# A change to a kernel

A Trainium2 kernel in raw Bass. Each change is traced through the code before it is run; then its result is given, and at the end why.

## The inputs

From the reference program:

~~~python
D_MODEL = 1024
BATCH = 1
SEQ = 1024
DEPTH = 2
DEC_BATCH = 8
DEC_SEQ = 4
PAST_LEN = 512
PAGE_SIZE = 128
HEAD_DIM = 128
N_MIXERS = 2
DIL_GROUPS = ((128, 1), (512, 4), (2048, 16))
N_GROUPS = len(DIL_GROUPS)
HEADS_PER_GROUP = 4
N_HEADS_A = N_GROUPS * HEADS_PER_GROUP
WIDTH_A_QKV = N_HEADS_A * HEAD_DIM
WIDTH_A_OUT = HEADS_PER_GROUP * HEAD_DIM
N_MEM = 256
MEM_HEADS = 4
WIDTH_MEM = MEM_HEADS * HEAD_DIM
N_HEADS_B = 8
WIDTH_B = N_HEADS_B * HEAD_DIM
CONV_W = 4
CHUNK = 64
BRANCH_A = WIDTH_A_OUT + WIDTH_MEM
BRANCH_B = WIDTH_B + WIDTH_MEM
IN_A = 3 * WIDTH_A_QKV + WIDTH_MEM + BRANCH_A
IN_B = 3 * WIDTH_B + 2 * N_HEADS_B + WIDTH_MEM + BRANCH_B
N_LAYERS_A = (DEPTH + 1) // 2
N_LAYERS_B = DEPTH // 2
N_BUCKETS = 32
MAX_EXACT = N_BUCKETS // 2
MAX_DIST = 2048
EPS = 1e-6
NEG = -1e30
SCALE = HEAD_DIM ** -0.5
kernel_name = 'dilated_swa_gated_delta_hybrid_step'
_drawn_inputs = setup_inputs
def setup_inputs(seed: int = 0) -> dict:
    key = jax.random.key(seed)
    ks = iter(jax.random.split(key, 32))
    def nrm(shape, scale):
        return jax.random.normal(next(ks), shape, jnp.float32) * scale
    def win(g):
        return (N_LAYERS_A, DEC_BATCH, min(DIL_GROUPS[g][0], PAST_LEN), HEADS_PER_GROUP, HEAD_DIM)
    mem_shape = (DEPTH, DEC_BATCH, N_MEM, MEM_HEADS, HEAD_DIM)
    dt = jnp.exp(jax.random.uniform(next(ks), (N_LAYERS_B, N_HEADS_B), jnp.float32,
                                    math.log(1e-3), math.log(1e-1)))
    return {
        'x_prompt': nrm((BATCH, SEQ, D_MODEL), 1.0),
        'x_sample': nrm((DEC_BATCH, DEC_SEQ, D_MODEL), 1.0),
        'cache_win_k0': nrm(win(0), 1.0),
        'cache_win_v0': nrm(win(0), 1.0),
        'cache_win_k1': nrm(win(1), 1.0),
        'cache_win_v1': nrm(win(1), 1.0),
        'cache_win_k2': nrm(win(2), 1.0),
        'cache_win_v2': nrm(win(2), 1.0),
        'state_conv': nrm((N_LAYERS_B, DEC_BATCH, CONV_W - 1, 3 * WIDTH_B), 1.0),
        'state_delta': nrm((N_LAYERS_B, DEC_BATCH, N_HEADS_B, HEAD_DIM, HEAD_DIM), 0.1),
        'cache_mem_k': nrm(mem_shape, 1.0),
        'cache_mem_v': nrm(mem_shape, 1.0),
        'mem_prompt': nrm((BATCH, N_MEM, D_MODEL), 1.0),
        'norm_w': 1.0 + nrm((DEPTH, D_MODEL), 0.02),
        'final_norm_w': 1.0 + nrm((D_MODEL,), 0.02),
        'rel_bias': nrm((N_BUCKETS, N_HEADS_A), 0.5),
        'w_in_a': nrm((N_LAYERS_A, D_MODEL, IN_A), D_MODEL ** -0.5),
        'w_out_a': nrm((N_LAYERS_A, BRANCH_A, D_MODEL), BRANCH_A ** -0.5),
        'w_in_b': nrm((N_LAYERS_B, D_MODEL, IN_B), D_MODEL ** -0.5),
        'conv_w': nrm((N_LAYERS_B, CONV_W, 3 * WIDTH_B), CONV_W ** -0.5),
        'a_log': jnp.log(jax.random.uniform(next(ks), (N_LAYERS_B, N_HEADS_B), jnp.float32, 1.0, 16.0)),
        'dt_bias': jnp.log(jnp.expm1(dt)),
        'o_norm_w': 1.0 + nrm((N_LAYERS_B, HEAD_DIM), 0.02),
        'w_out_b': nrm((N_LAYERS_B, BRANCH_B, D_MODEL), BRANCH_B ** -0.5),
        'w_mem_kv': nrm((DEPTH, D_MODEL, 2 * WIDTH_MEM), D_MODEL ** -0.5),
    }
def setup_inputs(seed=0):
    import zlib
    import numpy as np
    out = dict(_drawn_inputs(seed))
    spreads = {}
    factors = {}
    for name, (base, spread) in spreads.items():
        noise = np.random.default_rng([zlib.crc32(name.encode()), seed]).standard_normal(out[name].shape)
        drawn = base * np.exp(spread * noise) if base else spread * noise
        out[name] = jnp.asarray(drawn.astype(out[name].dtype))
    for name, factor in factors.items():
        out[name] = (out[name] * factor).astype(out[name].dtype)
    return out
~~~

## The kernel

This version passes the check below. Parts that the changes do not touch are left out, as marked.

~~~python
import math
from contextlib import ExitStack
import numpy as np
import concourse.bass as bass
from concourse import mybir
from concourse.alu_op_type import AluOpType as ALU
F32 = mybir.dt.float32
ACT = mybir.ActivationFunctionType
AX = mybir.AxisListType.X
P = 128
D = 1024
KD = D // P
SEQ = 1024
NT = SEQ // P
NB, DT = 8, 4
NS = NB * DT
TOK = SEQ + NS
E = 128
H = 4
# ... lines 20 to 22 left out
HB = 8
WB = HB * E
NMEM = 256
CW = 4
NBUCKET = 32
EPS = 1e-6
NEG = -1e30
SCALE = E ** -0.5
OW = E + 2
PART = TOK // 3
TAIL = SEQ - 2 * PART
RING = 4
# ... lines 35 to 45 left out
def shape_constants():
# ... lines 47 to 65 left out
    mats = [np.eye(P), j <= i, np.ones((P, P)),
# ... lines 67 to 76 left out
    mats = np.stack([np.asarray(m, np.float32) for m in mats], 1)
# ... lines 78 to 81 left out
(M_SCUM, M_SONE, M_SGE, M_SGT, M_SBLK, M_HSEL) = range(M_LEV + LEVELS, M_LEV + LEVELS + 6)
NMATS = M_HSEL + 1
def after(eng, sem, value):
    if not isinstance(value, int) or value > 0:
        eng.wait_ge(sem, value)
class Chain:
    def __init__(self, nc, eng, name):
        self.eng, self.sem, self.n = eng, nc.alloc_semaphore(name), 0
    def __call__(self, ins):
        self.n += 1
        ins.then_inc(self.sem, 1)
        self.eng.wait_ge(self.sem, self.n)
class Ring:
    def __init__(self, nc, tile, block_of):
        self.slots, self.block_of, self.begun = tile, block_of, 0
        self.loaded = [nc.alloc_semaphore(f"weights_loaded{i}") for i in range(RING)]
        self.used = nc.alloc_semaphore("weights_used")
    def load(self, sp, end):
        for b in range(self.begun, end):
            after(sp, self.used, b - RING + 1)
            sp.dma_start(self.slots[:, b % RING, :, :],
                         self.block_of(b).rearrange("(k p) c -> p k c", p=P)).then_inc(self.loaded[b % RING], 16)
        self.begun = max(self.begun, end)
    def wait(self, pe, b):
        pe.wait_ge(self.loaded[b % RING], 16 * (b // RING + 1))
def build(nc, ins, outs):
    (x_prompt, x_sample, ck0, cv0, ck1, cv1, ck2, cv2, state_conv, state_delta, cmk, cmv, mem_prompt,
     norm_w, final_w, rel_bias, w_in_a, w_out_a, w_in_b, conv_w, a_log, dt_bias, o_norm_w, w_out_b,
     w_mem, c_toep, c_samp, c_mats) = ins
# ... lines 111 to 120 left out
    at = [0]
    def take(*shape, rows=P):
        n = int(np.prod(shape))
        v = sb[0:rows, at[0]:at[0] + n]
        at[0] += n
        assert at[0] <= size, at
        if len(shape) == 2:
            v = v.rearrange("p (a b) -> p a b", b=shape[1])
        elif len(shape) == 3:
            v = v.rearrange("p (a b c) -> p a b c", b=shape[1], c=shape[2])
        return v
    mats = take(NMATS, P)
    mat = lambda m: mats[:, m, :]
    ident = mat(M_ID)
    hT_at = at[0]
    hT = take(KD, TOK)
    brT = take(12, TOK)
    NMB = 8
# ... lines 139 to 165 left out
    ring = Ring(nc, take(RING, KD, P), weight_block)
    mkT = take(2 * H, NMEM)
    mv = take(4, H * E)
# ... lines 169 to 172 left out
    bias_s = take(6, P)
    stat = take(64)
    epsc = take(1)
    rbase = at[0]
    bank = [nc.alloc_psum_tensor(f"bank{i}", [P, 512], F32) for i in range(8)]
    copies = nc.alloc_semaphore("copies")
    stored = {n: nc.alloc_semaphore(f"stored_{n}") for n in (
        "mem", "kv", "new_rows", "x1", "state", "conv", "sample_states0", "sample_states1", "y0", "y1")}
    w_out_in = [nc.alloc_semaphore(f"w_out_in{l}") for l in range(2)]
    phase_sems = []
    def sem(name):
        phase_sems.append(nc.alloc_semaphore(name))
        return phase_sems[-1]
    def phase_over():
        nc.clear_and_free_semaphores(list(phase_sems))
        phase_sems.clear()
        nc.all_engine_barrier()
    at[0] = rbase
# ... lines 191 to 194 left out
    b2 = take(H, P)
    ocomb = take(NT, P)
    wcomb = take(4, 3 * NT)
    og = [brT[:, 8 + g, 0:NT * OW].rearrange("p (a b) -> p a b", b=OW) for g in range(3)]
    ow = brT[:, 11, 0:NT * OW].rearrange("p (a b) -> p a b", b=OW)
    tabs_in = brT[0:33, 4:8, :].rearrange("p a b -> p (a b)")
    c_tp, c_sp = tabs_in[:, 0:9 * P], tabs_in[:, 9 * P:33 * P]
    relx = brT[0:33, 8, 0:12]
    memT = take(KD, 2, P)
    vT_m = take(2, NMEM)
# ... lines 205 to 324 stand in the diff
        pool.wait_ge(b2_set, 1)
        pool.wait_ge(tab_copied, 16)
        pool.dma_start(b01[:, :, :], bass.AP(toep.tensor, P - 1, [[3 * P - 1, P], [P * 3 * P, 2 * H], [1, 256]])
                       ).then_inc(tab_in, 16)
        for r in range(2):
# ... lines 330 to 344 stand in the diff
        @block.tensor
# ... lines 346 to 403 stand in the diff
    def permuted(v, g, u):
        if g != 1:
            return v[:, u * P:(u + 1) * P]
        o = 512 * (u // 4) + u % 4
        return v[:, o:o + 4 * P - 3:4]
    wide = lambda g, u: g == 3 or (g == 0 and u > 0) or (g == 1 and u >= 4)
    kprev = lambda g, u: u - 1 if g == 0 else u - 4
    m1_ev, m1_tr, m1_tev = (sem(f"mem1_{n}") for n in ("read", "turned", "turned_read"))
    (pj_done, pj_read, sc_done, sc_read, mx_done, p_done, p_norm, t_done, t_read, pv_done, o_read,
     og_out, og_in, comb_w, comb_e, comb_o) = (sem(n) for n in (
# ... lines 414 to 419 left out
    PARTS = [(j, k) for j in range(1, 9) for k in range(KD)]
# ... lines 421 to 425 left out
    def ended_beside(g, u):
        return [j for j, k in parts_beside(g, u) if k == KD - 1]
    with nc.Block() as block:
        @block.sync
        def _(sp):
            ring.load(sp, B0 + 6)
            for s in range(NSTAGE):
                h, g = s // 4, s % 4
                e0 = EBASE[g] + 56 * h
                if g < 3:
                    sp.wait_ge(t_read, e0 + (6, 6, 8)[g])
                    for src, dst in ((ktok, (pk0, pk1, pk2)[g]), (vtok, (pv0, pv1, pv2)[g])):
                        d = dst[0, 0, :, h, :]
                        if g == 0:
                            sp.dma_start(d, src[:, NT - 1, :]).then_inc(kv_out, 16)
                        elif g == 1:
                            sp.dma_start(d.rearrange("(i r) e -> i r e", r=4), src[:, 4:8, :]).then_inc(kv_out, 16)
                        else:
                            for r in range(2):
                                sp.dma_start(d.rearrange("(i a r) e -> r i a e", a=8, r=2)[r],
                                             src[64 * r:64 * r + 64, :, :]).then_inc(kv_out, 16)
# ... lines 447 to 472 left out
        def _(pe):
            def piece(s, j, ks=range(KD)):
                i, part_ = j // 3, j % 3
                b = 3 * s + i
                if ks[0] == 0:
                    if part_ == 0:
                        ring.wait(pe, B0 + b)
# ... lines 480 to 483 left out
                if ks[-1] == KD - 1:
                    m.then_inc(pj_done if part_ < 2 else ring.used, 1)
# ... lines 486 to 489 left out
            def mem_block(b):
                ring.wait(pe, BM + b)
                after(pe, m1_ev, b - 1)
                for k in range(KD):
                    m = nc.tensor.matmul(bank[b % 2][:, 0:NMEM], ring.slots[:, (BM + b) % RING, k, :], memT[:, k, :, :],
                                         start=k == 0, stop=k == KD - 1)
                m.then_inc(ring.used, 1)
            def mem_turn(b):
                pe.wait_ge(m1_ev, b + 1)
                after(pe, m1_tev, b)
                src = mkT[:, H + b, :] if b < 4 else vT_m[:, b % 2]
# ... lines 501 to 582 left out
        def _(act):
            def piece(s, j):
# ... lines 585 to 593 left out
                else:
                    act.wait_ge(ring.used, B0 + b + 1)
                n = PART if part_ < 2 else TAIL
                src, dst = bank[part_][:, 0:n], qkv[:, s % 2, i, part_ * PART:part_ * PART + n]
                if g == 2:
                    src = src.rearrange("e (i r) -> e i r", r=16)
                    dst = qkv[:, s % 2, i, 0:SEQ].rearrange("e (r i) -> e i r", r=16)[:, part_ * PART // 16:
                                                                                         (part_ * PART + n) // 16]
                m = nc.scalar.activation(dst, src, f)
                if part_ == 2:
                    if g < 3:
                        dst = (qs, ks, vs)[i][:, g, h * NS:(h + 1) * NS]
                    else:
                        dst = (qms[:, h * NS:(h + 1) * NS], zs[:, h, :], zs[:, H + h, :])[i]
                    m = nc.scalar.activation(dst, bank[2][:, TAIL:PART], f)
                m.then_inc(pj_read, 1)
            def exps(s, u):
# ... lines 611 to 616 left out
                else:
                    o = ow if g else og[0]
                    nm, l = o[:, u, E:E + 1], o[:, u, E + 1:E + 2]
                nc.scalar.activation(pr[:, x % 2, c:256], sS[:, x % 2, c:256], ACT.Exp, bias=nm,
                                     accum_out=l).then_inc(p_done, 1)
            for j in range(9):
                piece(0, j)
            for s in range(NSTAGE):
# ... lines 625 to 627 left out
                for u in range(8):
# ... lines 629 to 634 left out
                    if more:
                        for j in ended_beside(s % 4, u):
                            piece(s + 1, j)
                    else:
                        act.wait_ge(ring.used, BM + u + 1)
                        if u >= 4:
                            after(act, m1_tr, u - 1)
                        nc.scalar.copy(mkT[:, H + u, :] if u < 4 else vT_m[:, u % 2], bank[u % 2][:, 0:NMEM]
                                       ).then_inc(m1_ev, 1)
# ... lines 644 to 652 stand in the diff
            def top(s, u):
                g, x, h = s % 4, unit(s, u), s // 4
                c = 0 if wide(g, u) else P
                dve.wait_ge(sc_done, x + 1)
                after(dve, p_done, x - 1)
                if g == 3:
                    i = nc.vector.tensor_scalar(sS[:, x % 2, :], sB[x % 2][:, 0:256], SCALE, None, ALU.mult)
                else:
                    bias = b2[:, h, :] if g == 2 else b01[:, g * H + h, c:256]
                    i = nc.vector.scalar_tensor_tensor(out=sS[:, x % 2, c:256], in0=sB[x % 2][:, c:256], scalar=SCALE,
                                                       in1=bias, op0=ALU.mult, op1=ALU.add)
                i.then_inc(sc_read, 1)
                dve.wait_ge(sc_read, x + 1)
                nm = stat[:, u:u + 1] if g == 3 else (ow if g else og[0])[:, u, E:E + 1]
                nc.vector.reduce_max(nm, sS[:, x % 2, c:256], axis=AX, negate=True).then_inc(mx_done, 1)
            def normed(s, u):
                g, x, h = s % 4, unit(s, u), s // 4
                if g == 3:
                    dve.wait_ge(p_done, x + 1)
                    own(nc.vector.reciprocal(stat[:, 16 + u:17 + u], stat[:, 8 + u:9 + u]))
                    nc.vector.tensor_scalar(pr[:, x % 2, :], pr[:, x % 2, :], stat[:, 16 + u:17 + u], None,
# ... lines 674 to 688 left out
            def weights(h):
# ... lines 690 to 702 left out
                own(nc.vector.tensor_tensor(r, wcomb[:, 2, 0:NT], wcomb[:, 2, NT:2 * NT], ALU.add))
                own(nc.vector.tensor_tensor(r, r, wcomb[:, 2, 2 * NT:3 * NT], ALU.add))
                own(nc.vector.reciprocal(m, r))
# ... lines 706 to 708 left out
            def mem_turned(b):
                dve.wait_ge(m1_tr, b + 1)
                dst = (mk_tok if b < 4 else mv)[:, 2:4, (b % 4) * E:(b % 4 + 1) * E]
                nc.vector.tensor_copy(dst, bank[2][:, 0:NMEM].rearrange("p (c e) -> p c e", e=E)).then_inc(m1_tev, 1)
            for s in range(NSTAGE):
                h, g = s // 4, s % 4
                e = EBASE[g] + 56 * h
                if g < 3:
                    after(dve, kv_out, 16 * (8 * h + (0, 2, 4)[g]))
                    for t in range(4):
                        turned(e + t, vtok[:, 2 * t:2 * t + 2, :])
                    for t, u in enumerate(((6, 4) if g == 0 else (4, 6) if g == 1 else (0, 2, 4, 6))):
                        turned(e + 4 + t, ktok[:, u:u + 2, :])
                if g == 2:
# ... lines 723 to 728 stand in the diff
                        probs_turned(s, u - 1)
                    normed(s, u)
                    if u:
                        outputs(s, u - 1)
                    if u and s == NSTAGE - 1:
                        mem_turned(u - 1)
                    if g == 3 and u == 4:
                        weights(h)
                probs_turned(s, 7)
                if s == NSTAGE - 1:
                    mem_turned(7)
                outputs(s, 7)
                if g == 3:
                    for t in range(4):
                        e = EBASE[3] + 56 * h + 8 + t
                        dve.wait_ge(t_done, e + 1)
                        nc.vector.tensor_tensor(brT[:, h, t * 256:(t + 1) * 256], tB[e % 2][:, 0:256],
                                                qkv[:, s % 2, 1, t * 256:(t + 1) * 256], ALU.mult).then_inc(t_read, 1)
# ... lines 747 to 752 stand in the diff
                pool.wait_ge(comb_w, 2 * h + 2)
                after(pool, t_read, EBASE[4] * h)
                w = lambda g: wcomb[:, 2, g * NT:(g + 1) * NT].unsqueeze(2).to_broadcast([P, NT, E])
                own(nc.gpsimd.tensor_tensor(ocomb[:, :, :], og[0][:, :, 0:E], w(0), ALU.mult))
                own(nc.gpsimd.tensor_tensor(og[1][:, :, 0:E], og[1][:, :, 0:E], w(1), ALU.mult))
                own(nc.gpsimd.tensor_tensor(og[2][:, :, 0:E], og[2][:, :, 0:E], w(2), ALU.mult))
                own(nc.gpsimd.tensor_tensor(ocomb[:, :, :], ocomb[:, :, :], og[1][:, :, 0:E], ALU.add))
                nc.gpsimd.tensor_tensor(ocomb[:, :, :], ocomb[:, :, :], og[2][:, :, 0:E], ALU.add).then_inc(comb_o, 1)
    phase_over()
    def win_sources(c0, c1, c2):
        flat = lambda a: (lambda b: a[0, b].rearrange("t h e -> t (h e)"))
        f0, f1, f2 = flat(c0), flat(c1), flat(c2)
        tiles = [(f0, 0, None)]
        for t in range(DT):
            tiles.append((lambda b, t=t: f1(b)[t:PAST - 3 + t:4], 1, t))
        tiles.append((lambda b: f2(b).rearrange("(c r) e -> r c e", r=16)[0:DT], 2, None))
        return tiles
# ... lines 770 to 776 left out
    tiles = [[(b, c) for g in range(nset) for b in range(NB) for c in range(len(kc_)) if kc_[c][1] == g]
# ... lines 778 to 800 left out
    at[0] = rbase + 8 * D
# ... lines 802 to 805 left out
    xs, wb, junk, xo = take(2, D), take(D), take(D), take(2, D)
# ... lines 807 to 829 left out
        _, g, ts = SETS[a][0][c]
        return Z[a][g][:, b if ts is None else b * DT + ts, h * NS:(h + 1) * NS]
    rows = lambda n: P if n < NT else NS
    BY0, BT0, BK0, BS, BV = 0, 2, 4, 6, 7
    ldc = [sem(f"wa_cache_loaded{i}") for i in range(NC)]
    krd = [sem(f"wa_turn_read{i}") for i in range(2)]
    ldx = [sem(f"wa_x_loaded{i}") for i in range(2)]
    (zz, qz, ktd, nsd, nev, std, ssr, smx, sexp, sn, ptv, vd, oc, ob) = (
        sem(f"wa_{n}") for n in ("zeroed", "queries_spread", "turned", "new_scores", "new_read", "scores", "scores_read",
                                 "max", "exp", "softmax", "probs_spread", "values", "sums_copied", "sample_out"))
    (w_in, yd, ya, sq, root, nm, tr, eva, evv, spd, spr) = (sem(f"wa_{n}") for n in (
# ... lines 841 to 852 left out
    with nc.Block() as block:
        @block.sync
        def _(sp):
            loads = [(a, i, kv) for kv in range(2) for a, i in order]
            def load(n):
                a, i, kv = loads[n]
                b, c = tiles[a][i]
                if n >= NC:
                    pa, pi, pkv = loads[n - NC]
                    if pkv == 0:
                        sp.wait_ge(ktd, turns[("key", pa, pi)] + 1)
                    else:
                        sp.wait_ge(vd, nth[(pa, pi)] + 1)
                sp.dma_start(kc[:, n % NC, :], SETS[a][kv][c][0](b)).then_inc(ldc[n % NC], 16)
            late = [k for k in range(8) if k not in WO_EARLY]
            for n in range(NC):
                load(n)
                if n < len(late):
                    k = late[n]
                    sp.dma_start(wo[:, k, :], w_out_a[0][k * P:(k + 1) * P]).then_inc(w_out_in[0], 16)
            for n in range(NC, len(loads)):
                load(n)
        @block.gpsimd
        def _(pool):
            def x_load(n):
                if n >= 2:
                    pool.wait_ge(nm, n - 1)
                    pool.wait_ge(xout, 16 * (n - 1))
                pool.dma_start(xs[0:rows(n), n % 2], x0_of(n)).then_inc(ldx[n % 2], 16)
            def store(n):
                pool.wait_ge(ya, 2 * (n + 1))
                pool.dma_start(x1[n * P:n * P + rows(n)], xs[0:rows(n), n % 2]).then_inc(xout, 16)
# ... lines 885 to 890 left out
            pool.dma_start(wb, norm_w[1].unsqueeze(0).to_broadcast([P, D])).then_inc(w_in, 16)
# ... lines 892 to 894 left out
            for src, dsts in ((kn, (sk0, sk1, sk2)), (vn, (sv0, sv1, sv2))):
                for g in range(3):
                    m = dsts[g].shape[2]
                    for h in range(H):
                        pool.dma_start(dsts[g][0, :, m - DT:m, h, :], src[g][h * NS:(h + 1) * NS, :]).then_inc(outd, 16)
# ... lines 900 to 904 left out
        def _(pe):
# ... lines 906 to 944 left out
            def sample_step(t):
                kind, a, i = steps[t]
# ... lines 947 to 971 left out
            def sums_turned(a):
                pe.wait_ge(oc, a + 1)
                nc.tensor.transpose(turn_bank(("sum", a, 0))[:, 0:P], osum, ident).then_inc(ktd, 1)
            def x_turned(n):
# ... lines 976 to 979 left out
                for k in range(KD):
                    i = nc.tensor.transpose(bank[BT0 + k // 4][:, (k % 4) * r:(k % 4 + 1) * r],
                                            xo[0:r, n % 2, k * P:(k + 1) * P], ident[0:r, 0:r])
                    if k % 4 == 3:
                        i.then_inc(tr, 1)
# ... lines 985 to 1018 left out
        def _(act):
            def squared(n):
                r = rows(n)
                act.wait_ge(ya, 2 * (n + 1))
                if not n:
                    act.wait_ge(mem_out, 64)
                nc.scalar.activation(junk[0:r], xs[0:r, n % 2], ACT.Square, accum_out=stat[0:r, n:n + 1]).then_inc(sq, 1)
                act.wait_ge(sq, n + 1)
                nc.scalar.activation(stat[0:r, 16 + n:17 + n], stat[0:r, n:n + 1], ACT.Sqrt,
                                     scale=1.0 / D, bias=epsc[0:r]).then_inc(root, 1)
            def evacuate(n):
                act.wait_ge(tr, 2 * n + 1)
                r = rows(n)
                nc.scalar.copy(hT[:, 0:4, tok_cols(n)], bank[BT0][:, 0:4 * r].rearrange("p (k r) -> p k r", r=r)
                               ).then_inc(eva, 1)
            for t in range(LAST):
                s = steps[t] if t < len(steps) else None
                if s and s[0] == "key" and turns[s] % 2 == 0:
# ... lines 1037 to 1039 left out
                    nc.scalar.copy(kT[:, 0, :], bank[BK0][:, :]).then_inc(krd[0], 1)
# ... lines 1041 to 1051 left out
            for half in range(2):
                act.wait_ge(spd, half + 1)
                nc.scalar.copy(junk[:, half * 512:(half + 1) * 512], bank[BY0 + half][:, :]).then_inc(spr, 1)
# ... lines 1055 to 1058 left out
        def _(dve):
            own = Chain(nc, dve, "wa_dve")
            def add(n, half):
# ... lines 1062 to 1067 left out
                nc.vector.tensor_tensor(xs[0:r, n % 2, c], y[0:r, :], xs[0:r, n % 2, c], ALU.add).then_inc(ya, 1)
            def normed(n):
                r = rows(n)
                dve.wait_ge(root, n + 1)
                own(nc.vector.reciprocal(stat[0:r, 32 + n:33 + n], stat[0:r, 16 + n:17 + n]))
                if not n:
                    dve.wait_ge(w_in, 16)
                    dve.wait_ge(mem_out, 64)
                after(dve, tr, 2 * (n - 1))
                nc.vector.scalar_tensor_tensor(out=xo[0:r, n % 2], in0=xs[0:r, n % 2], scalar=stat[0:r, 32 + n:33 + n],
                                               in1=wb[0:r], op0=ALU.mult, op1=ALU.mult).then_inc(nm, 1)
            def evacuate(n):
                dve.wait_ge(tr, 2 * n + 2)
                r = rows(n)
                nc.vector.tensor_copy(hT[:, 4:8, tok_cols(n)], bank[BT0 + 1][:, 0:4 * r]
                                      .rearrange("p (k r) -> p k r", r=r)).then_inc(evv, 1)
# ... lines 1084 to 1102 left out
            def probs_spread(a):
                for part_ in range(2 - a):
# ... lines 1105 to 1108 left out
                    for k in range(n):
                        src = b[:, k * P:(k + 1) * P]
# ... lines 1111 to 1175 left out
    at[0] = rbase
# ... lines 1177 to 1189 left out
    S = take(2, P)
# ... lines 1191 to 1215 left out
        def _(sp):
            sp.wait_ge(wz, 1)
            sp.dma_start(wba[:, :, 0:16], w_in_b[0][:, 3 * WB:3 * WB + 2 * HB].rearrange("(k p) c -> p k c", p=P)).then_inc(gin, 16)
            sp.dma_start(ad[:, 0, :], a_log.to_broadcast([P, HB])).then_inc(gin, 16)
            sp.dma_start(ad[:, 1, :], dt_bias.to_broadcast([P, HB])).then_inc(gin, 16)
            sp.dma_start(wrow, conv_w[0].rearrange("w (b p) -> (w b) p", p=P)).then_inc(gin, 16)
            sp.dma_start(crow, state_conv[0].rearrange("b w c -> (b w) c")).then_inc(gin, 16)
            with nc.allow_non_contiguous_dma(reason="128 words, once"):
                sp.dma_start(onw, o_norm_w.rearrange("a e -> e a")).then_inc(gin, 16)
            ring.load(sp, B1 + RING)
            sp.wait_ge(stored["x1"], 16 * (NT + 1))
            sp.wait_ge(stored["new_rows"], 16 * 6 * H)
# ... lines 1228 to 1254 left out
        def _(pool):
            nc.gpsimd.memset(wba, 0.0).then_inc(wz, 1)
        @block.scalar
        def _(act):
            act.wait_ge(gin, 96)
            nc.scalar.activation(ad[:, 0, :], ad[:, 0, :], ACT.Exp)
            act.wait_ge(gpd, 2)
            act.wait_ge(gpr, 1)
            nc.scalar.copy(gate_rows[1], bank[6][:, 0:384]).then_inc(gpr, 1)
            act.wait_ge(gev, 1)
            nc.scalar.activation(gt[2], gt[1], ACT.Exp, scale=-1.0).then_inc(ge, 1)
            act.wait_ge(ge, 1)
            nc.scalar.activation(gt[3], gt[2], ACT.Ln, bias=1.0).then_inc(ge, 1)
            act.wait_ge(gev, 3)
            nc.scalar.activation(beta, lbeta, ACT.Exp)
            nc.scalar.activation(eg, gc, ACT.Exp)
            nc.scalar.activation(egl, gl, ACT.Exp)
            nc.scalar.activation(eglu, eglu, ACT.Exp)
            nc.scalar.activation(ekd, ekd, ACT.Exp).then_inc(ge, 1)
# ... lines 1274 to 1380 left out
    RQ, RK, LK, NC_, KD_, BI, RW, SO = range(8)
# ... lines 1382 to 1390 left out
    slots = [(1, 2)] * 4 + [(1, 1)] * 12
# ... lines 1392 to 1401 left out
    with nc.Block() as block:
        @block.sync
        def _(sp):
            def state_away(h):
                readout(sp, 2 * h + 1, f"su{NT - 1}")
                sp.dma_start(p_delta[0, 0, h], S[:, 0, :]).then_inc(s_out, 16)
            for b in range(3 * HB):
                if b % 3 == 2 and b // 3 >= 3:
                    state_away(b // 3 - 3)
                ring.load(sp, B1 + b + 1)
            state_away(HB - 3)
            ring.load(sp, B2 + RING)
            state_away(HB - 2)
            state_away(HB - 1)
            sp.wait_ge(s_out, 16 * HB)
# ... lines 1417 to 1535 left out
        def _(act):
# ... lines 1537 to 1570 left out
            def exps(G, name, buf, lo):
                readout(act, G, name)
                for n, c in enumerate(range(*GR[G % 2])):
                    i = nc.scalar.activation(buf[:, lo + n, :], buf[:, lo + n, :], ACT.Exp,
                                             bias=hd[:, G // 2 % 2, BI, c:c + 1])
                i.then_inc(exd, 1)
            def chunk_step(g, s):
# ... lines 1578 to 1586 left out
                elif x == "c":
# ... lines 1588 to 1590 left out
                    nc.scalar.activation(junk_s, o_sb[:, c, :], ACT.Square, scale=w[:, RQ, c:c + 1],
                                         accum_out=w[:, SO, c:c + 1]).then_inc(sqo, 1)
# ... lines 1593 to 1630 left out
        def _(dve):
            own = Chain(nc, dve, "b_dve")
            stepped = [0]
            def conv(g, i, w):
# ... lines 1635 to 1640 left out
                src = xpad[:, i, gr * 512 + w:gr * 512 + w + 512]
                dst = qkvT[:, h % 2, i, gr * 512:(gr + 1) * 512]
# ... lines 1643 to 1785 left out
        def _(pool):
# ... lines 1787 to 1790 left out
            def samples(h, i):
                b = i * HB + h
                xs = xpad_s[:, i, :].rearrange("p (b w) -> p b w", w=7)
# ... lines 1794 to 1847 left out
    at[0] = rbase
# ... lines 1849 to 1862 left out
    with nc.Block() as block:
        @block.sync
        def _(sp):
            for o, k0 in WB_EARLY:
                for k in range(2):
                    sp.dma_start(sb[:, o + k * D:o + (k + 1) * D], w_out_b[0][(k0 + k) * P:(k0 + k + 1) * P]
                                 ).then_inc(w_out_in[1], 16)
            ring.load(sp, B2 + 4 * H)
            sp.wait_ge(ncr, 6)
            sp.dma_start(p_conv[0, 0].rearrange("w (b p) -> w b p", p=P), conv_rows[0:3]).then_inc(nco, 16)
            sp.dma_start(s_conv[0].rearrange("b w (k p) -> (b w) k p", p=P), conv_rows[3:27]).then_inc(nco, 16)
            sp.wait_ge(nco, 32)
# ... lines 1875 to 1927 left out
        def _(act):
            def piece(s, j):
# ... lines 1930 to 1937 left out
                if i == 0:
                    if part_ == 0:
                        after(act, or2, 8 * (s - 1))
                    dst, dst_s = mq[:, s % 2, cs], qms[:, s * NS:(s + 1) * NS]
                elif i == 1:
                    dst, dst_s = zm[:, s % 2, cs], zs[:, HB + s, :]
                else:
                    if part_ == 0:
                        after(act, zo2, 2 * (s - 2) + i - 1)
                    dst, dst_s = zo[:, s % 2, i - 2, cs], zs[:, 2 * s + i - 2, :]
# ... lines 1948 to 1954 left out
            for s in range(H):
                more = s + 1 < H
                for u in range(8):
# ... lines 1958 to 1960 left out
                    nc.scalar.activation(pr2[:, x % 2, :], sS2[:, x % 2, :], ACT.Exp, bias=st2[:, u:u + 1],
                                         accum_out=st2[:, 8 + u:9 + u]).then_inc(ex2, 1)
# ... lines 1963 to 1966 left out
        def _(dve):
# ... lines 1968 to 1972 left out
            def normed(s, u):
# ... lines 1974 to 2005 left out
        def _(pool):
            for s in range(H):
                for i in range(2):
                    pool.wait_ge(pr2d, NP2 * s + 3 * (i + 3))
                    v = brT[:, 2 * s + i, 0:SEQ]
                    nc.gpsimd.tensor_tensor(v, v, zo[:, s % 2, i, 0:SEQ], ALU.mult).then_inc(zo2, 1)
# ... lines 2012 to 2015 left out
    at[0] = rbase + 8 * D
    stq, snew, vex = take(3, 4, P), take(2, 4, P), take(2, 4, P)
    sq = take(2, 256)
# ... lines 2019 to 2021 left out
    at[0] = WB_EARLY[1][0] + 2 * D
    MTs = take(2, P)
    at[0] = hT_at
    xs, wb, junk = take(2, D), take(D), take(D)
# ... lines 2026 to 2053 left out
    rows = lambda o: NS if tile_of[o] == NT else P
# ... lines 2055 to 2066 left out
    (w_in, yd, ya, sq_x, root, nm, spd, spr) = (sem(f"wb_{n}") for n in (
        "norm_w_in", "y_done", "y_added", "squared", "root", "normed", "sample_parts", "sample_parts_read"))
# ... lines 2069 to 2130 left out
            def x_load(o):
                if o >= 2:
                    pool.wait_ge(yo[o % 2], 16 * (o // 2))
                pool.dma_start(xs[0:rows(o), o % 2], x1_of(tile_of[o])).then_inc(ldx[o % 2], 16)
# ... lines 2135 to 2314 left out
                        nc.tensor.transpose(turn_bank(("sum", 0))[:, 0:P], osum, ident).then_inc(ktd, 1)
# ... lines 2316 to 2534 left out
        def _(sp):
            sp.wait_ge(copies, 16 * NCOPY)
# ... lines 2537 to 2559 left out
~~~

## The check

Each version is built for the chip and then run in the instruction-level simulator with its race detector on. The run must end, and the outputs must be finite and agree with the reference within bounds. A version can fail by a data race, a semaphore race, a deadlock, NaN or inf, wrong values, a read of memory that it has not written, or a refusal by the build. The simulator fills memory that was never written with NaN and refuses most reads of bytes that still belong to an earlier tile.

## Change 1, to the kernel above

~~~diff
--- before.py
+++ after.py
@@ -205,120 +205,58 @@
     mk_tok = take(4, H * E)
     wo_a = sb[:, rbase:rbase + 8 * D].rearrange("p (k c) -> p k c", c=D)
     WO_EARLY = (0, 1, 2, 7)
-    at[0] = rbase
-    tr_t = take(9, P)[0:H]
-    tr_s = take(24, P)[0:H]
-    const_in, tab_in = nc.alloc_semaphore("const_in"), nc.alloc_semaphore("tab_in")
+    const_in, tab_in, mats_in = (nc.alloc_semaphore(n) for n in ("const_in", "tab_in", "mats_in"))
     NTAB = 3 + H
     def copy_cache(pool, src, dst, n, drop):
         for b in range(0, NB, 2):
             pool.dma_start(dst[0, b:b + 2, 0:n - drop].rearrange("b t h e -> b (t h e)"),
                            src[0, b:b + 2, drop:n].rearrange("b t h e -> b (t h e)")).then_inc(copies, 16)
     NCOPY = 6 * NB // 2
-    def norm_phase(tag, base, tiles, load, weight, dest):
-        at[0] = base
-        xs, xn, wb, junk = take(3, D), take(2, D), take(D), take(D)
-        loaded = [sem(f"{tag}x_loaded{i}") for i in range(3)]
-        eps_set = sem(f"{tag}eps_set")
-        w_in, sq, root, normed, tr, ev_a, ev_v = (sem(f"{tag}{n}") for n in (
-            "w_in", "sq", "root", "normed", "tr", "ev_a", "ev_v"))
-        N = len(tiles)
-        nn = [sum(t[1] for t in tiles[:n + 1]) for n in range(N)]
-        src = lambda n: xn[:, n % 2] if tiles[n][1] else xs[:, n % 3]
-        with nc.Block() as block:
-            @block.sync
-            def _(sp):
-                sp.dma_start(mats[:, 0:1, :], c_mats[:, 0:P].rearrange("p (m c) -> p m c", c=P)).then_inc(w_in, 16)
-                sp.dma_start(wb, weight.unsqueeze(0).to_broadcast([P, D])).then_inc(w_in, 16)
-                for n, (rows, _) in enumerate(tiles):
-                    after(sp, tr, 2 * (n - 2))
-                    sp.dma_start(xs[0:rows, n % 3], load(n)).then_inc(loaded[n % 3], 16)
-                ring.load(sp, 2)
-                sp.dma_start(mats[:, 1:, :], c_mats[:, P:].rearrange("p (m c) -> p m c", c=P)).then_inc(const_in, 16)
-                sp.dma_start(c_tp, c_toep).then_inc(const_in, 16)
-                sp.dma_start(c_sp, c_samp).then_inc(const_in, 16)
-                ring.load(sp, RING)
-            @block.scalar
-            def _(act):
-                def evacuate(n):
-                    act.wait_ge(tr, 2 * n + 1)
-                    r = tiles[n][0]
-                    nc.scalar.copy(dest(n, 0), bank[2 * (n % 2)][:, 0:4 * r].rearrange("p (k r) -> p k r", r=r)
-                                   ).then_inc(ev_a, 1)
-                act.wait_ge(eps_set, 1)
-                for n, (rows, norm) in enumerate(tiles):
-                    if norm:
-                        act.wait_ge(loaded[n % 3], 16 * (n // 3 + 1))
-                        nc.scalar.activation(junk[0:rows], xs[0:rows, n % 3], ACT.Square,
-                                             accum_out=stat[0:rows, n:n + 1]).then_inc(sq, 1)
-                        act.wait_ge(sq, nn[n])
-                        nc.scalar.activation(stat[0:rows, 16 + n:17 + n], stat[0:rows, n:n + 1], ACT.Sqrt,
-                                             scale=1.0 / D, bias=epsc[0:rows]).then_inc(root, 1)
-                    if n:
-                        evacuate(n - 1)
-                evacuate(N - 1)
-            @block.vector
-            def _(dve):
-                own = Chain(nc, dve, f"{tag}dve")
-                nc.vector.memset(epsc, EPS).then_inc(eps_set, 1)
-                def evacuate(n):
-                    dve.wait_ge(tr, 2 * n + 2)
-                    r = tiles[n][0]
-                    nc.vector.tensor_copy(dest(n, 4), bank[2 * (n % 2) + 1][:, 0:4 * r]
-                                          .rearrange("p (k r) -> p k r", r=r)).then_inc(ev_v, 1)
-                dve.wait_ge(w_in, 32)
-                for n, (rows, norm) in enumerate(tiles):
-                    if norm:
-                        dve.wait_ge(root, nn[n])
-                        own(nc.vector.reciprocal(stat[0:rows, 32 + n:33 + n], stat[0:rows, 16 + n:17 + n]))
-                        after(dve, tr, 2 * (n - 1))
-                        nc.vector.scalar_tensor_tensor(out=xn[0:rows, n % 2], in0=xs[0:rows, n % 3],
-                                                       scalar=stat[0:rows, 32 + n:33 + n], in1=wb[0:rows],
-                                                       op0=ALU.mult, op1=ALU.mult).then_inc(normed, 1)
-                    if n:
-                        evacuate(n - 1)
-                evacuate(N - 1)
-            @block.tensor
-            def _(pe):
-                pe.wait_ge(w_in, 32)
-                for n, (rows, norm) in enumerate(tiles):
-                    if norm:
-                        pe.wait_ge(normed, nn[n])
-                    else:
-                        pe.wait_ge(loaded[n % 3], 16 * (n // 3 + 1))
-                    after(pe, ev_a, n - 1)
-                    after(pe, ev_v, n - 1)
-                    for k in range(KD):
-                        i = nc.tensor.transpose(bank[2 * (n % 2) + k // 4][:, (k % 4) * rows:(k % 4 + 1) * rows],
-                                                src(n)[0:rows, k * P:(k + 1) * P], ident[0:rows, 0:rows])
-                        if k % 4 == 3:
-                            i.then_inc(tr, 1)
     def part_in(k, part_):
         return hT[:, k, part_ * PART:(part_ + 1) * PART]
     def tok_cols(n):
         return slice(n * P, min((n + 1) * P, TOK))
+    XT = NT + 1
+    TILES = [XT, XT + 1] + list(range(XT))
+    rows_in = lambda n: NS if n == NT else P
     def dest_in(n, k):
-        return hT[:, k:k + 4, tok_cols(n)] if n <= NT else memT[:, k:k + 4, n - NT - 1, :]
+        return hT[:, k:k + 4, tok_cols(n)] if n < XT else memT[:, k:k + 4, n - XT, :]
     def load_in(n):
         if n < NT:
             return x_prompt[0, n * P:(n + 1) * P]
         if n == NT:
             return x_sample.rearrange("b t d -> (b t) d")
-        return mem_prompt[0, (n - NT - 1) * P:(n - NT) * P]
-    norm_phase("in_", rbase, [(P, 1)] * NT + [(NS, 1), (P, 0), (P, 0)], load_in, norm_w[0], dest_in)
-    phase_over()
-    mem_ev, mem_tr, mem_tev = (sem(n) for n in ("mem_ev", "mem_tr", "mem_tev"))
+        return mem_prompt[0, (n - XT) * P:(n - XT + 1) * P]
+    at[0] = rbase
+    xs, wb, junk = take(NT + 3, D), take(D), take(D)
+    assert at[0] <= rbase + 13600
+    tr_words = brT[0:H, 0:4, :].rearrange("p a b -> p (a b)")
+    tr_t = tr_words[:, 0:9 * P].rearrange("p (a b) -> p a b", b=P)
+    tr_s = tr_words[:, 9 * P:33 * P].rearrange("p (a b) -> p a b", b=P)
+    FRONT = [("tile", XT), ("tile", XT + 1), ("block", 0), ("block", 1), ("tile", 0), ("tile", 1), ("block", 2),
+             ("table", 0), ("tile", 2), ("table", 1), ("tile", 3), ("table", 2), ("block", 3), ("table", 3),
+             ("tile", 4), ("table", 4), ("tile", 5), ("table", 5), ("block", 4), ("table", 6), ("tile", 6),
+             ("table", 7), ("tile", 7), ("tile", 8), ("table", 8), ("block", 5), ("block", 6), ("block", 7)]
+    x_in = [sem(f"in_x_loaded{n}") for n in range(NT + 3)]
+    (eps_set, id_in, w_in, sq, root, normed, tr, ev_a, ev_v, mem_ev, mem_tr, mem_tev, rel_in, rel_set, tab_mm) = (
+        sem(f"in_{n}") for n in ("eps_set", "ident", "w_in", "sq", "root", "normed", "tr", "ev_a", "ev_v", "mem_read",
+                                 "mem_turned", "mem_turned_read", "rel_in", "rel_set", "table_mm"))
+    tab_row, tab_out = nc.alloc_semaphore("table_row"), nc.alloc_semaphore("table_out")
+    tab_copied, b2_set = nc.alloc_semaphore("table_copied"), nc.alloc_semaphore("b2_set")
     mem_out = stored["mem"]
-    rel_in, rel_set, tab_mm, tab_row, tab_out, b2_set = (sem(n) for n in (
-        "rel_in", "rel_set", "table_mm", "table_row", "table_out", "b2_set"))
-    tab_copied = nc.alloc_semaphore("table_copied")
-    def tables_in(pool):
+    def mem_rows_out(sp, l):
+        for dst, src in ((p_mk, mk_tok), (p_mv, mv)):
+            sp.dma_start(dst[l, 0].rearrange("(c p) h e -> p c (h e)", p=P),
+                         src[:, 2 * l:2 * l + 2, :]).then_inc(mem_out, 16)
+    def tables_out(pool):
         pool.wait_ge(tab_row, 9)
         pool.dma_start(toep_rows.rearrange("(g h) c -> h g c", h=H),
                        tr_t.rearrange("h (g a) b -> h g (a b)", g=3)).then_inc(tab_out, 16)
         pool.dma_start(sampb.rearrange("h t c -> h (t c)"), tr_s.rearrange("h a b -> h (a b)")).then_inc(tab_out, 16)
+    def tables_in(pool):
         pool.wait_ge(tab_out, 32)
         pool.dma_start(toep, toep_rows.unsqueeze(1).to_broadcast([3 * H, P, 3 * P])).then_inc(tab_copied, 16)
+        nc.gpsimd.memset(b2[:, :, :], NEG).then_inc(b2_set, 1)
         for h in range(H):
             pool.dma_start(bias_s[h * NS:(h + 1) * NS].rearrange("p g c -> p (g c)"),
                            sampb[h].unsqueeze(0).to_broadcast([NB, DT, 6 * P])).then_inc(tab_in, 16)
@@ -330,15 +268,34 @@
             pool.dma_start(b2[64 * r:64 * r + 64, :, 64 * r:64 * r + 64],
                            bass.AP(toep.tensor, 2 * H * P * 3 * P + 63,
                                    [[3 * P - 1, 64], [P * 3 * P, H], [1, 64]])).then_inc(tab_in, 16)
-    def mem_rows_out(sp, l):
-        for dst, src in ((p_mk, mk_tok), (p_mv, mv)):
-            sp.dma_start(dst[l, 0].rearrange("(c p) h e -> p c (h e)", p=P),
-                         src[:, 2 * l:2 * l + 2, :]).then_inc(mem_out, 16)
     with nc.Block() as block:
         @block.sync
         def _(sp):
+            def x_load(n):
+                sp.dma_start(xs[0:rows_in(n), n], load_in(n)).then_inc(x_in[n], 16)
+            sp.dma_start(mats[:, 0:1, :], c_mats[:, 0:P].rearrange("p (m c) -> p m c", c=P)).then_inc(id_in, 16)
+            x_load(XT)
+            x_load(XT + 1)
+            ring.load(sp, 2)
+            x_load(0)
+            sp.dma_start(wb, norm_w[0].unsqueeze(0).to_broadcast([P, D])).then_inc(w_in, 16)
+            x_load(1)
+            ring.load(sp, 3)
             sp.wait_ge(rel_set, 1)
             sp.dma_start(relx[0:NBUCKET, :], rel_bias).then_inc(rel_in, 16)
+            sp.dma_start(c_tp, c_toep).then_inc(const_in, 16)
+            x_load(2)
+            x_load(3)
+            ring.load(sp, 4)
+            sp.dma_start(c_sp, c_samp).then_inc(const_in, 16)
+            x_load(4)
+            x_load(5)
+            ring.load(sp, 5)
+            x_load(6)
+            x_load(7)
+            x_load(8)
+            ring.load(sp, NMB + 2)
+            sp.dma_start(mats[:, 1:, :], c_mats[:, P:].rearrange("p (m c) -> p m c", c=P)).then_inc(mats_in, 16)
             ring.load(sp, NMB + RING)
             sp.wait_ge(mem_tev, 8)
             mem_rows_out(sp, 0)
@@ -346,58 +303,122 @@
         def _(pe):
             def turn(b):
                 pe.wait_ge(mem_ev, b + 1)
-                after(pe, mem_tev, b - 1)
+                after(pe, mem_tev, b)
                 src = mkT[:, b, :] if b < 4 else vT_m[:, b % 2]
                 for c in range(2):
-                    i = nc.tensor.transpose(bank[2 + b % 2][:, c * P:(c + 1) * P], src[:, c * P:(c + 1) * P], ident)
+                    i = nc.tensor.transpose(bank[6][:, c * P:(c + 1) * P],
+                                            src[:, c * P:(c + 1) * P], ident)
                 i.then_inc(mem_tr, 1)
-            def tables():
-                pe.wait_ge(const_in, 48)
-                pe.wait_ge(rel_in, 16)
-                for m in range(9):
-                    g = m if m < 3 else (m - 3) // 2
-                    rhs = c_tp[:, m * 3 * P:(m + 1) * 3 * P] if m < 3 else c_sp[:, (m - 3) * 512:(m - 2) * 512]
-                    after(pe, tab_row, m - 3)
-                    nc.tensor.matmul(bank[4 + m % 4][0:H, 0:rhs.shape[1]], relx[:, g * H:(g + 1) * H], rhs,
-                                     start=True, stop=True).then_inc(tab_mm, 1)
-            for b in range(NMB):
-                if b == 2:
-                    tables()
+            def tile(n):
+                r, x = rows_in(n), TILES.index(n)
+                if n < XT:
+                    pe.wait_ge(normed, n + 1)
+                else:
+                    pe.wait_ge(x_in[n], 16)
+                after(pe, ev_a, x - 1)
+                after(pe, ev_v, x - 1)
+                for k in range(KD):
+                    i = nc.tensor.transpose(bank[2 * (x % 2) + k // 4][:, (k % 4) * r:(k % 4 + 1) * r],
+                                            xs[0:r, n, k * P:(k + 1) * P], ident[0:r, 0:r])
+                    if k % 4 == 3:
+                        i.then_inc(tr, 1)
+            def table(m):
+                if m == 0:
+                    pe.wait_ge(rel_in, 16)
+                    pe.wait_ge(const_in, 32)
+                g = m if m < 3 else (m - 3) // 2
+                rhs = c_tp[:, m * 3 * P:(m + 1) * 3 * P] if m < 3 else c_sp[:, (m - 3) * 512:(m - 2) * 512]
+                after(pe, tab_row, m)
+                nc.tensor.matmul(bank[7][0:H, 0:rhs.shape[1]], relx[:, g * H:(g + 1) * H], rhs,
+                                 start=True, stop=True).then_inc(tab_mm, 1)
+            def mem_block(b):
+                if b == 0:
+                    pe.wait_ge(ev_a, 2)
+                    pe.wait_ge(ev_v, 2)
                 ring.wait(pe, b)
                 after(pe, mem_ev, b - 1)
                 for k in range(KD):
-                    i = nc.tensor.matmul(bank[b % 2][:, 0:NMEM], ring.slots[:, b % RING, k, :],
+                    i = nc.tensor.matmul(bank[4 + b % 2][:, 0:NMEM], ring.slots[:, b % RING, k, :],
                                          memT[:, k, :, :], start=k == 0, stop=k == KD - 1)
                 i.then_inc(ring.used, 1)
                 if b:
                     turn(b - 1)
+            pe.wait_ge(id_in, 16)
+            for kind, n in FRONT:
+                if kind == "tile":
+                    tile(n)
+                elif kind == "table":
+                    table(n)
+                else:
+                    mem_block(n)
             turn(NMB - 1)
         @block.scalar
         def _(act):
-            for b in range(NMB):
-                act.wait_ge(ring.used, b + 1)
-                if b >= 4:
-                    after(act, mem_tr, b - 1)
-                dst = mkT[:, b, :] if b < 4 else vT_m[:, b % 2]
-                nc.scalar.copy(dst, bank[b % 2][:, 0:NMEM]).then_inc(mem_ev, 1)
+            def rooted(n):
+                r = rows_in(n)
+                act.wait_ge(x_in[n], 16)
+                nc.scalar.activation(junk[0:r], xs[0:r, n], ACT.Square, accum_out=stat[0:r, n:n + 1]).then_inc(sq, 1)
+                act.wait_ge(sq, n + 1)
+                nc.scalar.activation(stat[0:r, 16 + n:17 + n], stat[0:r, n:n + 1], ACT.Sqrt,
+                                     scale=1.0 / D, bias=epsc[0:r]).then_inc(root, 1)
+            act.wait_ge(eps_set, 1)
+            for kind, n in FRONT:
+                if kind == "tile":
+                    if n + 2 < XT:
+                        rooted(n + 2)
+                    x = TILES.index(n)
+                    r = rows_in(n)
+                    act.wait_ge(tr, 2 * x + 1)
+                    nc.scalar.copy(dest_in(n, 0), bank[2 * (x % 2)][:, 0:4 * r].rearrange("p (k r) -> p k r", r=r)
+                                   ).then_inc(ev_a, 1)
+                elif kind == "block":
+                    if n < 2:
+                        rooted(n)
+                    act.wait_ge(ring.used, n + 1)
+                    if n >= 4:
+                        after(act, mem_tr, n - 1)
+                    dst = mkT[:, n, :] if n < 4 else vT_m[:, n % 2]
+                    nc.scalar.copy(dst, bank[4 + n % 2][:, 0:NMEM]).then_inc(mem_ev, 1)
+        @block.vector
+        def _(dve):
+            own = Chain(nc, dve, "in_dve")
+            def norm(n):
+                r = rows_in(n)
+                dve.wait_ge(root, n + 1)
+                own(nc.vector.reciprocal(stat[0:r, 32 + n:33 + n], stat[0:r, 16 + n:17 + n]))
+                if not n:
+                    dve.wait_ge(w_in, 16)
+                nc.vector.scalar_tensor_tensor(out=xs[0:r, n], in0=xs[0:r, n], scalar=stat[0:r, 32 + n:33 + n],
+                                               in1=wb[0:r], op0=ALU.mult, op1=ALU.mult).then_inc(normed, 1)
+            def mem_turned(b):
+                dve.wait_ge(mem_tr, b + 1)
+                dst = (mk_tok if b < 4 else mv)[:, 0:2, (b % 4) * E:(b % 4 + 1) * E]
+                nc.vector.tensor_copy(dst, bank[6][:, 0:NMEM]
+                                      .rearrange("p (c e) -> p c e", e=E)).then_inc(mem_tev, 1)
+            nc.vector.memset(epsc, EPS).then_inc(eps_set, 1)
+            nc.vector.memset(relx, NEG).then_inc(rel_set, 1)
+            for kind, n in FRONT:
+                if kind == "tile":
+                    if n == XT + 1:
+                        norm(0)
+                    elif n < NT:
+                        norm(n + 1)
+                    x = TILES.index(n)
+                    r = rows_in(n)
+                    dve.wait_ge(tr, 2 * x + 2)
+                    nc.vector.tensor_copy(dest_in(n, 4), bank[2 * (x % 2) + 1][:, 0:4 * r]
+                                          .rearrange("p (k r) -> p k r", r=r)).then_inc(ev_v, 1)
+                elif kind == "table":
+                    dve.wait_ge(tab_mm, n + 1)
+                    w = 3 * P if n < 3 else 512
+                    dst = tr_t[:, 3 * n:3 * n + 3, :] if n < 3 else tr_s[:, n - 3:24:6, :]
+                    nc.vector.tensor_copy(dst, bank[7][0:H, 0:w].rearrange("h (a b) -> h a b", b=P)).then_inc(tab_row, 1)
+                elif n:
+                    mem_turned(n - 1)
+            mem_turned(NMB - 1)
         @block.gpsimd
         def _(pool):
-            tables_in(pool)
-        @block.vector
-        def _(dve):
-            nc.vector.memset(relx, NEG).then_inc(rel_set, 1)
-            nc.vector.memset(b2[:, :, :], NEG).then_inc(b2_set, 1)
-            for m in range(9):
-                dve.wait_ge(tab_mm, m + 1)
-                n = 3 * P if m < 3 else 512
-                dst = tr_t[:, 3 * m:3 * m + 3, :] if m < 3 else tr_s[:, m - 3:24:6, :]
-                nc.vector.tensor_copy(dst, bank[4 + m % 4][0:H, 0:n].rearrange("h (a b) -> h a b", b=P)
-                                      ).then_inc(tab_row, 1)
-            for b in range(NMB):
-                dve.wait_ge(mem_tr, b + 1)
-                dst = (mk_tok if b < 4 else mv)[:, 0:2, (b % 4) * E:(b % 4 + 1) * E]
-                nc.vector.tensor_copy(dst, bank[2 + b % 2][:, 0:NMEM].rearrange("p (c e) -> p c e", e=E)
-                                      ).then_inc(mem_tev, 1)
+            tables_out(pool)
     phase_over()
     ENT = (14, 14, 16, 12)
     EBASE = (0, 14, 28, 44, 56)
@@ -644,9 +665,6 @@
         @block.vector
         def _(dve):
             own = Chain(nc, dve, "dve_a")
-            dve.wait_ge(tab_in, 16 * NTAB)
-            for g in range(3):
-                own(nc.vector.tensor_tensor(bias_s[:, 2 * g + 1, :], bias_s[:, 2 * g + 1, :], mat(M_SBLK), ALU.add))
             def turned(e, dst, w=256, lo=0):
                 dve.wait_ge(t_done, e + 1)
                 nc.vector.tensor_copy(dst, tB[e % 2][:, lo:lo + w]).then_inc(t_read, 1)
@@ -723,6 +741,13 @@
                     dve.wait_ge(og_out, 16 * (4 * h + 2))
                 if g == 1:
                     after(dve, og_out, 16 * 4 * h)
+                if s == 0:
+                    dve.wait_ge(tab_in, 16 * NTAB)
+                if s == 1:
+                    dve.wait_ge(mats_in, 16)
+                    for t in range(3):
+                        own(nc.vector.tensor_tensor(bias_s[:, 2 * t + 1, :], bias_s[:, 2 * t + 1, :], mat(M_SBLK),
+                                                    ALU.add))
                 for u in range(8):
                     top(s, u)
                     if u:
@@ -747,6 +772,7 @@
         @block.gpsimd
         def _(pool):
             own = Chain(nc, pool, "pool_a")
+            tables_in(pool)
             for h in range(H):
                 copy_cache(pool, *((ck1, sk1, 512, DT), (cv1, sv1, 512, DT), (ck0, sk0, 128, DT),
                                    (cv0, sv0, 128, DT))[h])
~~~

### Trace

1. Hunks in order.
 - Hunk 1 drops the rbase `tr_t`/`tr_s`, adds `mats_in`, and removes `norm_phase` with its block and its `phase_over()`. It adds `XT = 9`, `TILES`, `xs, wb, junk = take(NT + 3, D), take(D), take(D)`, `tr_words` over brT[0:4, 0:4], `FRONT`, eleven `x_in` semaphores and fifteen others. `tab_row`, `tab_out`, `tab_copied`, `b2_set` are allocated outside the phase list. `tables_out` is split from `tables_in`, which now memsets b2 on Pool.
 - Hunk 2 gives SP a single merged load order.
 - Hunk 3 rewrites PE, ACT and DVE over FRONT, with `tables_out(pool)` on Pool: banks 0-3 for tiles, 4-5 for blocks, 6 for turns, 7 for tables.
 - Hunk 4 removes the head of phase A's DVE code (`tab_in` wait, bias_s adds).
 - Hunk 5 puts these at s == 0 and s == 1.
 - Hunk 6 calls `tables_in(pool)` in phase A.

2. Space. 11 + 1 + 1 takes of 1024 words give 13312, and the assert allows 13600. Does this reach memT, which now is written while xs lives? Some of the takes before `b2` are left out, so memT's offset cannot be formed from printed lines alone. The likely ones: qkv 2*3*1056 = 6336, ktok and vtok 2048, sS, pr and a transposed copy 512 each, b01 2048, sum 11968; then b2 512, ocomb 1024, wcomb 96 give 13600 exactly. That equals the asserted bound, so xs/wb/junk stop 288 words short of memT, and vT_m and mk_tok lie beyond it.

3. `tr_words`: 4 * 1056 = 4224 = 33 * 128, so tr_t (1152) and tr_s (3072) fill it exactly. tabs_in is brT blocks 4-7, relx block 8; no overlap. `tr_s[:, n - 3:24:6, :]` gives four rows of 128 = 512 words for n = 3..8, matching `bank[7][0:H, 0:512]`.

4. Tile path orders. FRONT's tiles run 9, 10, 0, ..., 8, which is TILES, so `TILES.index(n)` gives x = 0..10 in issue order. Tile x writes banks 2*(x%2) and the next one after `ev_a`, `ev_v` >= x-1, i.e. tiles 0..x-2 evacuated. At x = 2 the wait is 1, at x = 10 it is 9. ACT waits tr 2x+1 and reads the even bank while PE fills the odd one; DVE waits 2x+2. No bank is shared.

5. Are the memory tiles indexed right? n = 9: `mem_prompt[0, 0:128]`, dest memT[..., 0, :]; n = 10: rows 128..255, dest index 1. n = 8: 32 rows, hT columns 1024..1055. All 8 k slices are written by ACT (0-3) and DVE (4-7). Block 0 waits ev_a 2 and ev_v 2 before it reads memT.

6. Is there a cycle around block 0? DVE at tile 10 does `norm(0)` before its evacuation, and norm(0) waits root 1. ACT reaches `rooted(0)` at ("block", 0), after evacuating tiles 9 and 10, and before `act.wait_ge(ring.used, 1)`. Those evacuations need `eps_set`, which DVE's first memset gives, and tr 1 and 3, which PE gives from x_in[9], x_in[10], id_in. rooted(0) needs x_in[0]; SP issues that after `ring.load(sp, 2)` with no wait, and wb follows. So root 1 arrives, DVE evacuates tile 10, ev_v = 2, block 0 runs. No cycle.

7. Middle and last trips. ACT roots 0 and 1 at blocks 0 and 1, then n+2 at tile n up to 8 at tile 6, so sq and root count in order. DVE norms n+1 at tile n, last norm(8) at tile 7; PE tile n waits normed n+1. For tile 4: norm(4) is done at DVE tile 3, needing root 5 from ACT tile 2, both earlier in FRONT. Tile 8 needs norm(8) from tile 7, root 9 from tile 6. Every wait points backward.

8. SP. `sp.wait_ge(rel_set, 1)` is met by a DVE memset at the queue's start. Ring: b = 0..3 need nothing. b = 4 needs used 1, and x_load(6) sits behind it; block 0 does not need tile 6, so it passes. b = 5..9 need used 2..6, b = 10, 11 need 7, 8. PE block b needs load b, which needs block b-4 only. Each slot semaphore has one load in flight, as load b follows use of b-4, which waited for its load.

9. Blocks and turns. Block b writes bank 4 + b%2 after mem_ev b-1, so block b-2 is copied out. turn(b) writes bank 6 after mem_tev b; DVE does mem_turned(b-1) at block b, after PE's turn(b-1) in the same entry. Turn(6), in block 7, needs mem_tev 6, from DVE at block 6. ACT overwrites vT_m[b%2] for b >= 4 after mem_tr b-1, so turn(b-2) is complete. Final turn(7) and mem_turned(7) pair up.

10. Tables. Table m waits tab_row m, so bank 7 is emptied each time; DVE takes tables in the same FRONT positions. Table 0 waits rel_in 16 and const_in 32. const_in now has exactly two DMAs, both summed. The partial count hazard of two DMAs on one semaphore does not arise, because the wait is for the full total (the Trainium skill, DMA: Bandwidth & Descriptors, says only the full amount means landed).

11. In-place norm: `out=xs[0:r, n], in0=xs[0:r, n]`. ACT's Square reads the same bytes; ACT then waits `sq`, issues Sqrt, and DVE waits root n+1. The read is complete. The reciprocal is held by `own`. The operands are fp32 in SBUF starting at partition 0. The fp32 two-tensor form stays in 1x, so split-halves streaming is not in play. junk is rewritten only after the previous `sq` wait.

12. Does a DMA outlive the block? The two DMAs of tables_out reading brT[0:4, 0:4] are not waited for on tab_out within it. tab_out is not in phase_sems, so no clear races it. Phase A's printed writer of brT[:, h] runs at g == 3, s = 3; DVE waited tab_in 112 at s == 0, and Pool issued those DMAs only after tab_out 32. That closes it for DVE writers. Cleared semaphores with DMA increments (x_in, id_in, w_in, rel_in) are each waited for by an engine in the block.

13. tables_in in phase A. Pool waits tab_out 32, copies toep, memsets b2, loads bias_s, waits b2_set 1 and tab_copied 16, then b01 and two b2 loads. 4 + 1 + 2 = 7 = NTAB. b2 is SBUF, legal for Pool, and the DMA waits on the memset's own increment. The bytes of b01 and b2 held xs/wb/junk; the barrier ends those users. First reader is top(0, 0), after the tab_in wait. Pool's chain depends on nothing in phase A, so DVE's later wait cannot cycle.

14. mats. Removed: const_in 48, which covered mats[:, 1:]. Now only DVE waits mats_in 16, at s == 1, before using M_SBLK; later phases come after the barrier. Printed PE uses in phase A are ident only, covered by id_in. Phase A lines left out might use another matrix; that cannot be seen. bias_s is first read in a later phase as far as printed.

15. Semaphores: four more persistent ones (mats_in, tab_row, tab_out, b2_set). The total cannot be formed from the printed lines.

16. Weighing. No fault found on any printed line. The riskiest new access is the DMA read of tr_words, which `pool.wait_ge(tab_out, 32)` followed by `dve.wait_ge(tab_in, 16 * NTAB)` also covers. What remains is unseen use of mats or of the front region in phase A, and the semaphore count. The forecast is that the version passes.

Verdict before the run: it passes the check (chance of passing: 87 in 100).

### Result

The version passed the check. It also gave the right result on a Trainium2 chip.

## Why change 1 passed

A near version failed with a data race:

~~~text
PsumBankConflict: PSUM bank conflict (core 0): PE WRITE(bank6) and the earlier DVE READ(bank6) both use PSUM bank 6, partitions 0-31, and nothing orders them: the earlier instruction is DVE instruction #45 and engine PE is only synchronized with DVE instructions through #41.
Prior Instruction I-513 : DVE TensorCopy wait:S[in_mem_turned]>=5 out=[dt.float32@arena_set+29568:[[52900, 128], [512, 2], [1, 128]]] in=[dt.float32@bank6_set:[[512, 128], [1, 256]]]  update:S[in_mem_turned_read]++1
[cut]
~~~

From that version to this one:

~~~diff
--- before.py
+++ after.py
@@ -304,8 +304,8 @@
             def turn(b):
                 pe.wait_ge(mem_ev, b + 1)
-                after(pe, mem_tev, b - 1)
+                after(pe, mem_tev, b)
                 src = mkT[:, b, :] if b < 4 else vT_m[:, b % 2]
                 for c in range(2):
-                    i = nc.tensor.transpose(bank[6][:, 256 * (b % 2) + c * P:256 * (b % 2) + (c + 1) * P],
+                    i = nc.tensor.transpose(bank[6][:, c * P:(c + 1) * P],
                                             src[:, c * P:(c + 1) * P], ident)
                 i.then_inc(mem_tr, 1)
@@ -394,5 +394,5 @@
                 dve.wait_ge(mem_tr, b + 1)
                 dst = (mk_tok if b < 4 else mv)[:, 0:2, (b % 4) * E:(b % 4 + 1) * E]
-                nc.vector.tensor_copy(dst, bank[6][:, 256 * (b % 2):256 * (b % 2) + NMEM]
+                nc.vector.tensor_copy(dst, bank[6][:, 0:NMEM]
                                       .rearrange("p (c e) -> p c e", e=E)).then_inc(mem_tev, 1)
             nc.vector.memset(epsc, EPS).then_inc(eps_set, 1)
~~~

The riskiest place is bank 6, which now serves every turn. `turn(b)` writes it on PE and `mem_turned(b)` reads it on DVE. `after(pe, mem_tev, b)` lets turn b start only when all b earlier reads are done. DVE cannot read turn b before `dve.wait_ge(mem_tr, b + 1)`.

The near version split the bank into column halves, `256 * (b % 2)`, and waited for `b - 1` reads. Turn 5 then needed only four reads. The message names the fifth, `wait:S[in_mem_turned]>=5`, which is `mem_turned(4)`. The PE write is likely turn 5, in block 6.

The counts agree. Going back from #45 come table 8's copy, tile 8's and tile 7's evacuations, then norm(8) at #41, which tile 8's `normed` wait covers. The bytes were disjoint but the bank and partitions were shared. The rule comes from the message, and the Trainium skill's PSUM page agrees: a TensorE write and a VectorE read of one bank × quadrant collide even at disjoint columns. The old kernel used `bank[2 + b % 2]`, two real banks, so `b - 1` was enough there.

The wait closes no cycle: turn 6 needs six reads, and the sixth is DVE's work at block 6, which waits only for turn 5.

The trace in hindsight. The forecast was right. Step 9 decided it: "turn(b) writes bank 6 after mem_tev b", followed to turn 6 and the final pair. It reached the line that the near run proves necessary, though step 16 ranked the DMA read of `tr_words` as riskier. Step 14 has two slips that do not change the outcome. It says that `bias_s` is first read in a later phase, but the adds at s == 1 already read it in phase A, after the `tab_in` wait at s == 0 has covered its loads. It also speaks of printed PE uses of `ident` in phase A, while the printed PE lines there use no matrix of `mats` at all.

Step 2 rests on guessed takes for left-out lines; its sum, 11968 + 512 + 1024 + 96 = 13600, does match the printed assert. Steps 14 and 15 left open any unseen use of `mats` or `bias_s` and the semaphore total. The pass settles that the build accepts the semaphores and space, and that the simulator met no early read; the chip gave the right result as well.

To carry over. When double-buffered PSUM tiles are merged into one bank, check that the producer waits for the immediately preceding read, not the one before it: disjoint columns of one bank × quadrant do not separate two engines.
